# A change to a kernel

A Trainium2 kernel in raw Bass. Each change is traced through the code before it is run; then its result is given, and at the end why.

## The inputs

From the reference program:

~~~python
D_MODEL = 1024
BATCH = 1
SEQ = 512
DEPTH = 4
N_MIXERS = 4
EPS = 1e-6
CONV_WIDTH = 1024
CONV_K = 3
FOX_HEADS = 8
FOX_HEAD_DIM = 128
FOX_WIDTH = FOX_HEADS * FOX_HEAD_DIM
Q_BLOCK = 128
GDN_HEADS = 8
GDN_HEAD_DIM = 128
GDN_WIDTH = GDN_HEADS * GDN_HEAD_DIM
GDN_CONV_K = 4
GDN_CHUNK = 64
SWA_HEADS = 16
SWA_KV_HEADS = 4
SWA_GROUP = SWA_HEADS // SWA_KV_HEADS
SWA_HEAD_DIM = 64
SWA_WIDTH = SWA_HEADS * SWA_HEAD_DIM
SWA_KV_WIDTH = SWA_KV_HEADS * SWA_HEAD_DIM
WINDOW = 128
ROPE_THETA = 10000.0
N_CONV_LAYERS = (DEPTH + 3) // 4
N_FOX_LAYERS = (DEPTH + 2) // 4
N_GDN_LAYERS = (DEPTH + 1) // 4
N_SWA_LAYERS = DEPTH // 4
DEPTH_2 = 2
N_MIXERS_2 = 2
PLE_DIM = 256
D_FF = 4 * D_MODEL
HG_KDIM = 128
HG_HEADS = D_MODEL // HG_KDIM
HG_VDIM = D_MODEL // HG_HEADS
HG_QK = HG_HEADS * HG_KDIM
HG_V = HG_HEADS * HG_VDIM
HG_CHUNK = 64
N_HGRN = (DEPTH_2 + 1) // 2
MLA_HEADS = 16
MLA_Q_RANK = 384
MLA_KV_RANK = 256
MLA_NOPE = 128
MLA_ROPE = 64
MLA_V = 128
ROPE_BASE = 10000.0
def setup_inputs(seed=0):
    out = dict(first_inputs(seed))
    for name, value in second_inputs(seed + 1).items():
        if name != "x":
            out[name + "_2"] = value
    return out
def setup_inputs(seed=0):
    import zlib
    import numpy as np
    out = dict(_drawn_inputs(seed))
    spreads = {}
    factors = {'swa_sinks': 8.0, 'mla_q_norm_2': 5.824}
    for name, (base, spread) in spreads.items():
        noise = np.random.default_rng([zlib.crc32(name.encode()), seed]).standard_normal(out[name].shape)
        drawn = base * np.exp(spread * noise) if base else spread * noise
        out[name] = __import__('jax').numpy.asarray(drawn.astype(out[name].dtype))
    for name, factor in factors.items():
        out[name] = (out[name] * factor).astype(out[name].dtype)
    return out
~~~

## The kernel

This version passes the check below. Parts that the changes do not touch are left out, as marked.

~~~python
import math
from contextlib import ExitStack
import concourse.bass as bass
import numpy as np
from concourse import mybir
F32 = mybir.dt.float32
F32R = mybir.dt.float32r
I32 = mybir.dt.int32
ALU = mybir.AluOpType
ACT = mybir.ActivationFunctionType
AX = mybir.AxisListType
P = 128
S = 512
D = 1024
DT = D // P
EPS = 1e-6
NEG = -1.0e30
SLOTS = 4
AHEAD = SLOTS - 1
CH = 64
NCH = S // CH
H8 = 8
# ... lines 23 to 73 left out
def param_columns():
    at, cols = 0, {}
    for name, n in PARAMS:
        cols[name] = at
        at += n
    for name in HEAD_COLS:
        cols[name] = at
# ... lines 81 to 90 left out
FIRST_JOB = {}
N_JOBS = 0
for _name, _n in JOBS:
    FIRST_JOB[_name] = N_JOBS
# ... lines 95 to 123 left out
RAW = {"conv": (4, "norm_w", 0), "fox": (2, "norm_w", DT), "gdn": (2, "norm_w", 2 * DT), "swa": (2, "norm_w", 3 * DT),
# ... lines 125 to 134 left out
class Chain:
    def __init__(self, eng, sem):
        self.eng, self.sem, self.base, self.k = eng, sem, 0, 0
    def step(self, ins):
        ins.then_inc(self.sem, 1)
        self.k += 1
    def wait(self):
        self.eng.wait_ge(self.sem, self.base + self.k)
    def enter(self, i, per):
        self.entry = self.base + self.k
        self.base, self.k, self.per = self.entry + i * per, 0, per
# ... lines 146 to 150 left out
def hybrid_stack(nc, weights, x_t, p_t, consts, masks, params, positions, positions_2, sinks, out):
# ... lines 152 to 157 left out
    cols, n_params = param_columns()
    ctx = ExitStack()
    with ctx:
        def sb(name, shape, dt=F32):
            return ctx.enter_context(nc.sbuf_tensor(name, shape, dt))
# ... lines 163 to 167 left out
        def sem(name):
            if name not in sems:
                sems[name] = ctx.enter_context(nc.semaphore(name))
            return sems[name]
        K = Names()
        K.nc, K.sem, K.cols, K.out, K.weights, K.x_t, K.p_t, K.masks = nc, sem, cols, out, weights, x_t, p_t, masks
        K.consts_in, K.params_in, K.positions, K.positions_2, K.sinks_in = consts, params, positions, positions_2, sinks
        K.const, K.const_r = both("const", [P, n_const])
        K.param = sb("param", [P, n_params])
        K.sinks = sb("sink_rows", [P, 16])
        K.hg_cols = sb("hg_columns", [P, 2 * DT])
        K.raw = sb("weights_raw", [P, SLOTS, D])
        K.w_hi = sb("weights_high", [P, SLOTS, D], F32R)
        K.w_lo = sb("weights_low", [P, SLOTS, D], F32R)
        K.X = sb("residual", [P, DT, S])
        K.M = sb("mixed", [P, DT, S])
        K.act_hi = sb("activations_high", [P, 2 * DT, S], F32R)
        K.act_lo = sb("activations_low", [P, 2 * DT, S], F32R)
        K.ident_r = sb("ident_r", [P, P], F32R)
        K.mask_r = sb("mask_r", [P, 2 * P], F32R)
        K.sel_r = sb("select_rows", [P, 2, P], F32R)
        K.sq = sb("squares", [P, 2, S])
        K.rstd, K.rstd_r = both("rstd", [P, S])
        K.root, K.root_r = both("root", [P, S])
        K.y, K.y_r = both("to_split", [P, 2, S])
        K.work = sb("work", [P, WORK])
        K.ps = [ctx.enter_context(nc.psum_tensor(f"bank{k}", [P, S], F32)) for k in range(8)]
        K.job_sems = dict(raw=[sem(f"raw_full{k}") for k in range(SLOTS)], high=sem("weights_high_ready"),
                          low=sem("weights_low_ready"), done=sem("jobs_done"),
                          bank=[sem(f"bank_free{k}") for k in range(SLOTS)])
        def c(name, parts=P):
            a, w = const_cols[name]
            return K.const[0:parts, a:a + w]
        K.c = c
        K.col = lambda name, j: K.param[:, cols[name] + j:cols[name] + j + 1]
# ... lines 203 to 208 left out
        def _(sync):
# ... lines 210 to 236 left out
        def _(pool):
            pool.sem_inc(K.job_sems["low"], 2 * SLOTS)
            for k in (2, 6):
                pool.dma_start(K.X[:, k:k + 2, :], x_t[k * P:(k + 2) * P, :].rearrange("(t p) s -> p t s", p=P)) \
# ... lines 241 to 247 stand in the diff
        def _(act):
            e = Names()
# ... lines 250 to 257 left out
        def _(pe):
# ... lines 259 to 263 left out
        def _(dve):
            e = Names()
            e.eng, e.K, e.steps = dve, K, Chain(dve, sem("vector_steps"))
            for k in range(SLOTS):
                dve.sem_inc(K.job_sems["bank"][k], 1)
# ... lines 269 to 271 left out
def weight_high(e, c, i=None):
    js, s, off = e.K.job_sems, c % SLOTS, 0 if i is None else i
    e.eng.wait_ge(js["raw"][s], off * 16 + 16 * (c // SLOTS + 1))
    if c >= SLOTS:
        e.eng.wait_ge(js["done"], off * SLOTS + c - SLOTS + 1)
    e.K.nc.scalar.activation(e.K.w_hi[:, s, :], e.K.raw[:, s, :], ACT.Copy).then_inc(js["high"], 1)
# ... lines 278 to 282 left out
def weight_low(e, c, i=None):
    K, s, off = e.K, c % SLOTS, 0 if i is None else i
    e.eng.wait_ge(K.job_sems["high"], off * SLOTS + c + 1)
    for part in (slice(0, D // 2), slice(D // 2, D)):
        K.nc.gpsimd.tensor_tensor(K.w_lo[:, s, part], K.raw[:, s, part], K.w_hi[:, s, part].bitcast(F32),
                                  ALU.subtract).then_inc(K.job_sems["low"], 1)
def weights_low(e, first, end):
    trips = (end - first) // SLOTS
    with e.eng.Fori(0, trips) as i:
        for r in range(SLOTS):
            weight_low(e, first + r, i)
    for c in range(first + trips * SLOTS, end):
        weight_low(e, c)
# ... lines 296 to 298 left out
def bank_of(e, c):
    return e.K.ps[c % SLOTS]
def release(e, c):
    e.eng.sem_inc(e.K.job_sems["bank"][c % SLOTS], 1)
# ... lines 303 to 311 left out
    K, s = e.K, c % SLOTS
# ... lines 313 to 315 left out
        first, last = start and n == 0, stop and n == len(tiles) - 1
        K.nc.tensor.matmul(dst, wh, K.act_hi[:, t, :], start=first, stop=False)
        K.nc.tensor.matmul(dst, wh, K.act_lo[:, t, :], start=False, stop=False)
        ins = K.nc.tensor.matmul(dst, wl, K.act_hi[:, t, :], start=False, stop=last)
    return ins
A_TILES = list(range(DT))
B_TILES = list(range(DT, 2 * DT))
def job(e, c, i=None, tiles=A_TILES):
    for _ in job_parts(e, c, i, tiles):
# ... lines 325 to 336 left out
    K, (n, feats) = e.K, STAT_SIZE[stage]
# ... lines 338 to 347 left out
    K = e.K
    for _ in range(n):
# ... lines 350 to 352 left out
def stat_tensor(e, stage, fill=None):
    K, (n, _) = e.K, STAT_SIZE[stage]
# ... lines 355 to 357 left out
        first = FIRST_SQUARE[stage]
        e.eng.wait_ge(K.sem("square_used"), first + n - LATE_SQUARES)
        K.nc.tensor.matmul(K.ps[STAT_BANK][:, :], K.c("ones")[:, 0:P], K.root[:, :], start=True, stop=False) \
# ... lines 361 to 364 left out
            K.nc.tensor.matmul(K.ps[STAT_BANK][:, :], K.c("ones")[:, 0:P], K.sq[:, t % 2, :], start=False,
                               stop=t == first + n - 1).then_inc(K.sem("square_used"), 1)
# ... lines 367 to 371 left out
        K.nc.tensor.matmul(K.ps[STAT_BANK][:, :], K.c("ones")[:, 0:P], K.sq[:, t % 2, :],
                           start=k == 0, stop=k == n - 1).then_inc(K.sem("square_used"), 1)
    if n == DT:
        keep_busy(e, 4)
def inverse_root(e, out, tmp, src, bias=None):
    e.steps.step(e.K.nc.scalar.activation(tmp, src, ACT.Ln, bias=e.K.c("eps") if bias is None else bias))
    e.steps.wait()
    return e.K.nc.scalar.activation(out, tmp, ACT.Exp, scale=-0.5)
def root_scalar(e, stage, preload=True):
    K, (n, _) = e.K, STAT_SIZE[stage]
# ... lines 382 to 387 left out
    bias = K.c("eps_squared") if stage in ("hg", "mla_q", "mla_kv") else K.c("eps")
# ... lines 389 to 396 left out
    K, t = e.K, FIRST_SQUARE[stage] + k
# ... lines 398 to 401 left out
    K, t, v = e.K, FIRST_SQUARE[stage] + k, e.K.nc.vector
# ... lines 403 to 406 left out
        ins = v.tensor_tensor(total, total, sq, ALU.add)
    elif stage in MLA_SUMS:
        ins = v.scalar_tensor_tensor(total, K.root[:, :], EPS, sq, ALU.mult, ALU.add)
    else:
        ins = v.tensor_copy(total, sq)
# ... lines 412 to 415 left out
    K = e.K
# ... lines 417 to 430 left out
def raw_col(K, stage, k):
    _, name, first = RAW[stage]
# ... lines 433 to 437 left out
    K = e.K
# ... lines 439 to 442 left out
    K = e.K
# ... lines 444 to 456 left out
    K, (n, _) = e.K, STAT_SIZE[stage]
# ... lines 458 to 463 left out
    K.nc.tensor.matmul(K.ps[STAT_BANK][:, :], K.c("ones")[:, 0:P], total, start=True, stop=True) \
# ... lines 465 to 484 left out
def renorm_vector(e, stage, c, fix_at=4):
    K, v, order = e.K, e.K.nc.vector, list(RAW).index(stage)
# ... lines 487 to 513 left out
    c0 = FIRST_JOB[phase]
# ... lines 515 to 520 left out
HELD = DT - 1
class Begun:
    def __init__(self, e, phase, split, n):
        c0 = FIRST_JOB[phase]
        self.e, self.c0, self.split, self.n = e, c0, split, n
        self.parts = [job_parts(e, c0 + r, None, B_TILES) for r in range(n)]
    def by_tiles(self, early):
        for tiles in (range(early), range(early, HELD)):
            for parts in self.parts:
                for k in tiles:
                    split_wait(self.e, self.split, k + 1)
                    next(parts)
                    yield
    def chunks(self):
        for parts in self.parts:
            for k in range(HELD):
                split_wait(self.e, self.split, k + 1)
                next(parts)
                yield
# ... lines 540 to 546 left out
    c0 = FIRST_JOB[phase]
# ... lines 548 to 565 left out
    K, n, first = e.K, i * SLOTS + r, FIRST_SQUARE[stage]
# ... lines 567 to 570 left out
        step = "swa" if stage == "hg" else XSTEPS[XSTEPS.index(stage) - 1]
# ... lines 572 to 577 left out
    K, n, first = e.K, i * SLOTS + r, FIRST_SQUARE[stage]
# ... lines 579 to 583 left out
    K, c0, v, stage = e.K, FIRST_JOB[phase], e.K.nc.vector, SUMMED_BY[phase]
# ... lines 585 to 607 left out
    K, b = e.K, conv_buffers(e.K)
# ... lines 609 to 614 left out
    K, jobs = e.K, [job_parts(e, c + r, None, A_TILES, "opened") for r in range(4)]
# ... lines 616 to 630 left out
    c0 = FIRST_JOB["conv"]
# ... lines 632 to 642 left out
    b.c, b.z, b.u, b.t, b.taps = w[:, 0:512], w[:, 512:1024], w[:, 1024:1538], w[:, 1540:2052], w[:, 2052:2055]
# ... lines 644 to 646 left out
    K, b, c0 = e.K, conv_buffers(e.K), FIRST_JOB["conv"]
# ... lines 648 to 688 left out
                K.nc.scalar.activation(b.opened[0], bank_of(e, c0)[:, :], ACT.Copy).then_inc(K.job_sems["bank"][c0 % SLOTS], 1)
# ... lines 690 to 704 left out
    K, b, c0, v = e.K, conv_buffers(e.K), FIRST_JOB["conv"], e.K.nc.vector
# ... lines 706 to 771 left out
def evacuated(e, c, i=None):
    off = 0 if i is None else i
    e.eng.wait_ge(e.K.job_sems["bank"][c % SLOTS], off + c // SLOTS + 2)
# ... lines 775 to 799 left out
def fox_pe(e):
    K, b, nc, c0 = e.K, fox_buffers(e.K), e.K.nc, FIRST_JOB["fox"]
# ... lines 802 to 807 left out
    def head(i, more):
        fill = all_parts(*[job_parts(e, c0 + 3 + r, i) for r in range(4 if more else 1)])
# ... lines 810 to 828 left out
        def values():
# ... lines 830 to 838 left out
        for step, q, parts in ((scores, 1, 4), (transposed, 0, 2), (scores, 2, 3), (transposed, 1, 2),
                               (scores, 3, 4), (transposed, 2, 4), (transposed, 3, 2)):
# ... lines 841 to 852 left out
    begun = Begun(e, "fox_out", "fox_y", 4)
    head(H8 - 1, False)
    begun.finish()
def fox_act(e):
    K, b, nc, c0, cf = e.K, fox_buffers(e.K), e.K.nc, FIRST_JOB["fox"], FIRST_JOB["fox_f"]
    st = e.steps
# ... lines 859 to 866 left out
    nc.scalar.activation(b.e[0:H8, :], b.e[0:H8, :], ACT.Ln, bias=K.c("ones")[0:H8, 0:1]).then_inc(K.sem("fox_ln"), 1)
# ... lines 868 to 870 left out
    def head(i, more, first=False):
        for r in range(3):
            job_wait(e, c0 + r, i)
            nc.scalar.activation((b.q, b.k, b.v)[r], bank_of(e, c0 + r)[:, :], ACT.Copy,
                                 scale=P ** -0.5 if r == 0 else 1.0).then_inc(K.job_sems["bank"][(c0 + r) % SLOTS], 1)
            if first and r == 0:
                weight_high(e, c0 + 1 + AHEAD)
        if first:
            weight_high(e, c0 + 2 + AHEAD)
        weight_high(e, c0 + 3 + AHEAD, i)
        for q in range(QT):
            e.eng.wait_ge(K.sem("fox_nmax"), i * QT + q + 1)
            if q >= 2:
                e.eng.wait_ge(K.sem("fox_t_ready"), i * 5 + q)
            nc.scalar.activation(b.p[:, q % 2, 0:(q + 1) * P], K.ps[4 + q % 2][:, 0:(q + 1) * P], ACT.Exp,
                                 bias=b.nmax[:, q:q + 1], accum_out=b.sum[:, q:q + 1]).then_inc(K.sem("fox_e"), 1)
            if more and q >= 2:
                weight_high(e, c0 + q + 2 + AHEAD, i)
        job_wait(e, c0 + 3, i)
        nc.scalar.activation(b.z, bank_of(e, c0 + 3)[:, :], ACT.Silu).then_inc(K.job_sems["bank"][(c0 + 3) % SLOTS], 1)
        if not more:
            weight_high(e, FIRST_JOB["fox_out"] + AHEAD)
        y_pair_scalar(e, "fox_y", i)
        if more:
            weight_high(e, c0 + 6 + AHEAD, i)
# ... lines 896 to 900 left out
def fox_dve(e):
# ... lines 902 to 937 left out
    with e.eng.Fori(0, H8) as i:
# ... lines 939 to 967 left out
        v.tensor_tensor(K.y[:, 0, :], K.ps[OUT_BANK][:, :], b.z, ALU.mult).then_inc(K.sem("y_done"), 1)
        y_pair_vector(e, "fox_y", i)
        e.eng.sem_inc(K.sem("fox_o_used"), 1)
# ... lines 971 to 978 stand in the diff
        u = self.uses.index(use)
        b = u % len(self.banks)
        per_trip = len(range(b, len(self.uses), len(self.banks)))
        return u, b, u // len(self.banks), per_trip
    def bank(self, use):
        return self.e.K.ps[self.banks[self.find(use)[1]]]
    def begin(self):
        for f in self.free:
            self.e.eng.sem_inc(f, 1)
    def claim(self, use, i):
        _, b, k, per = self.find(use)
        self.e.eng.wait_ge(self.free[b], i * per + k + 1)
# ... lines 991 to 997 stand in the diff
        _, b, k, per = self.find(use)
        self.e.eng.wait_ge(self.free[b], i * per + k + 2)
def job_with_waits(e, c, i, tiles, split, skip=0):
    parts = job_parts(e, c, i, tiles)
# ... lines 1002 to 1010 left out
def job_parts(e, c, i=None, tiles=A_TILES, signal=None):
    K, s, dst = e.K, c % SLOTS, bank_of(e, c)[:, :]
    job_start(e, c, i, 1)
    for k, t in enumerate(tiles):
        if k == DT // 2:
            second_half(e, c, i)
        wh, wl = K.w_hi[:, s, k * P:(k + 1) * P], K.w_lo[:, s, k * P:(k + 1) * P]
        K.nc.tensor.matmul(dst, wh, K.act_hi[:, t, :], start=k == 0, stop=False)
        K.nc.tensor.matmul(dst, wh, K.act_lo[:, t, :], start=False, stop=False)
        ins = K.nc.tensor.matmul(dst, wl, K.act_hi[:, t, :], start=False, stop=k == len(tiles) - 1)
        if k == len(tiles) - 1:
            ins.then_inc(K.sem(signal) if signal else K.job_sems["done"], 1)
        yield ins
def take(parts, n):
    for _ in range(n):
        next(parts, None)
def all_parts(*gens):
    for g in gens:
        for part in g:
            yield part
GC = 128
NG = S // GC
# ... lines 1033 to 1039 stand in the diff
     b.sf, b.qkt, b.nwt, b.vn, b.st) = carve(
        K, (3, 516), (3, S), (3, S), (12,), (S,), (S,), (NG, 64), (NG, H8), (NG,), (NG,), (NG,), (NG,),
        (2,), (NG, 64), (NG, 64), (NG, 64), (NG, 64), (NG, 64), (NG, 64), (NG, GC), (NG, GC), (S,), (2, P), (2, P))
# ... lines 1043 to 1063 left out
def gdn_pe(e):
    K, b, nc, c0, mm = e.K, gdn_buffers(e.K), e.K.nc, FIRST_JOB["gdn"], e.K.nc.tensor.matmul
    ring = Ring(e, "gdn_aux", (4, 5, 6), GDN_USES)
    ident, ones = K.c("ident"), K.c("ones")[:, 0:P]
    raw_opening(e, "gdn", FIRST_JOB["gdn_ba"])
    keys, values = job_parts(e, c0 + 1), job_parts(e, c0 + 2)
    for k in range(DT):
        split_wait(e, "gdn_h", k + 1)
# ... lines 1072 to 1097 stand in the diff
            for c in range(NG):
                for n in parts:
# ... lines 1100 to 1102 left out
        def token_major(use, part):
            ring.claim(use, i)
            settle(e)
# ... lines 1106 to 1112 stand in the diff
            ring.claim(use, i)
            ring.written(mm(bank(use)[:, :], sel, rows, start=True, stop=True))
        take(fill, 1)
        e.eng.wait_ge(K.sem("gdn_normed"), i * 2 + 2)
        def products(use, rhs):
            ring.claim(use, i)
            settle(e)
            for c in range(NG):
# ... lines 1121 to 1127 stand in the diff
                ring.wait_read(f"dt{l - 1}", i)
            ring.claim(f"w{l}", i)
# ... lines 1130 to 1188 left out
        e.eng.wait_ge(K.sem("gdn_o_free"), i + 1)
        ring.claim("kst", i)
        ring.wait_read("wt", i)
        O = K.ps[7]
        for c in range(NG):
# ... lines 1194 to 1203 left out
            if c < NG - 1:
# ... lines 1205 to 1207 left out
                else:
                    ring.written(ins)
            ins = mm(block(O, c), vn, b.qkt[:, c, :], start=c == 0, stop=c == NG - 1, skip_group_check=True)
            if c < NG - 1:
# ... lines 1212 to 1232 stand in the diff
    head(H8 - 1, False)
    begun.finish()
def gdn_act(e):
# ... lines 1236 to 1238 left out
    def step(ins):
        st.step(ins)
        st.wait()
    cb = FIRST_JOB["gdn_ba"]
    one = K.c("ones")[:, 0:1]
# ... lines 1244 to 1252 stand in the diff
        e.eng.wait_ge(K.sem("gdn_conv"), j * 3 + part + 1)
        act(b.x[:, part, :], b.t[:, part, :], ACT.Silu).then_inc(K.sem("gdn_silu"), 1)
        e.eng.wait_ge(K.sem("gdn_silu"), j * 3 + part + 1)
        if i is None:
            act(b.t[:, part, :], b.x[:, part, :], ACT.Square).then_inc(K.sem("gdn_square"), 1)
        else:
            step(act(b.t[:, part, :], b.x[:, part, :], ACT.Square))
            act(b.sum_hi[part], b.t[:, part, :], ACT.Copy).then_inc(K.sem("gdn_square"), 1)
    def roots(i=None):
# ... lines 1262 to 1272 stand in the diff
        act(at(K.act_hi, i + DT), b.o, ACT.Copy).then_inc(K.sem("split_high_done"), 1)
    weight_high(e, cb + AHEAD)
    root_scalar(e, "gdn")
# ... lines 1276 to 1284 left out
    act(beta, beta, ACT.Exp, scale=-1.0).then_inc(K.sem("gdn_beta"), 1)
    take(h, 1)
    e.eng.wait_ge(K.sem("gdn_dt"), 1)
    step(act(b.eg[32:40, :], b.eg[32:40, :], ACT.Exp))
    act(b.eg[32:40, :], b.eg[32:40, :], ACT.Ln, bias=one[32:40, :]).then_inc(K.sem("gdn_ln"), 1)
    take(h, 1)
# ... lines 1291 to 1328 stand in the diff
            if more and l == 4:
                weight_high(e, c0 + 5 + AHEAD, i)
            if more and l == 5:
                fetch(1, i)
        ring.wait("w6", i)
# ... lines 1334 to 1336 left out
        ring.wait("wt", i)
# ... lines 1338 to 1348 left out
        square = act(b.r, K.ps[7][:, :], ACT.Square, scale=P ** -0.5)
        if more:
# ... lines 1351 to 1366 stand in the diff
    head(H8 - 1, False, False)
    y_high(H8 - 1)
    swa_angles_act(e)
# ... lines 1370 to 1382 stand in the diff
        tt(b.o, b.o, b.z, ALU.mult).then_inc(K.sem("y_done"), 1)
        e.eng.wait_ge(K.sem("split_high_done"), i + FIRST_SPLIT["gdn_y"] + 1)
        tt(at(K.act_lo, i + DT), b.o, at(K.act_hi, i + DT).bitcast(F32), ALU.subtract).then_inc(K.sem("split_done"), 1)
# ... lines 1386 to 1388 left out
def gdn_dve(e):
# ... lines 1390 to 1392 left out
    gates, tmp, gated = b.gates, b.tmp, slice(32, 40)
# ... lines 1394 to 1404 left out
    def step(ins):
        st.step(ins)
        st.wait()
    n_sel = const_at("gdn_sel")
    def across(a):
# ... lines 1410 to 1421 stand in the diff
            for n in range(1, 4):
                ins = v.scalar_tensor_tensor(t, u[:, n:n + S], b.taps[:, 4 * part + n:4 * part + n + 1], t,
                                             ALU.mult, ALU.add)
                if n < 3:
                    step(ins)
                else:
                    ins.then_inc(K.sem("gdn_conv"), 1)
                yield
    def normalize(i=None):
        j = 0 if i is None else i + 1
        for part in range(2):
# ... lines 1433 to 1447 stand in the diff
    v.scalar_tensor_tensor(eg, x, -1.0, x, ALU.mult, ALU.min).then_inc(K.sem("gdn_dt"), 1)
# ... lines 1449 to 1451 left out
    st.step(v.memset(b.row1.bitcast(F32), 0.0))
# ... lines 1453 to 1491 stand in the diff
        if not first:
# ... lines 1493 to 1557 left out
        for c in range(NG):
# ... lines 1559 to 1571 left out
            if c < NG - 1:
                if c:
                    e.eng.wait_ge(K.sem("gdn_k_ready"), i * 2 + c)
                else:
                    ring.wait("kst", i)
# ... lines 1577 to 1585 left out
                if c == NG - 2:
                    e.eng.wait_ge(K.sem("gdn_state"), i * 3 + NG - 1)
                    e.eng.sem_inc(ring.free[ring.find("kst")[1]], 1)
# ... lines 1589 to 1592 left out
    with e.eng.Fori(0, H8 - 2) as k:
        st.enter(k, GDN_STEPS)
        head(k + 1, True)
        st.leave(H8 - 2)
# ... lines 1597 to 1603 stand in the diff
    v.tensor_tensor(b.o, b.o, b.r, ALU.mult).then_inc(K.sem("y_done"), 1)
    e.eng.wait_ge(K.sem("split_high_done"), split)
    v.tensor_tensor(K.act_lo[:, last + DT, :], b.o, K.act_hi[:, last + DT, :].bitcast(F32),
                    ALU.subtract).then_inc(K.sem("split_done"), 1)
# ... lines 1608 to 1615 left out
    def step(ins):
        e.steps.step(ins)
        e.steps.wait()
# ... lines 1619 to 1663 left out
def swa_pe(e):
# ... lines 1665 to 1686 left out
    ahead = job_parts(e, cq + 1)
# ... lines 1688 to 1695 left out
    begun = Begun(e, "swa_out", "swa_y", 4)
# ... lines 1697 to 1758 left out
def swa_act(e):
# ... lines 1760 to 1772 left out
    for t in range(SWA_STEPS):
# ... lines 1774 to 1779 left out
        for half in range(2):
# ... lines 1781 to 1786 left out
            act(b.es[:, 4 * half:4 * half + 4], b.nmax[:, 4 * half:4 * half + 4], ACT.Exp,
                bias=K.sinks[:, 2 * t + half:2 * t + half + 1]).then_inc(K.sem("swa_e"), 1)
# ... lines 1789 to 1809 left out
    def step(ins):
        st.step(ins)
        st.wait()
# ... lines 1813 to 1962 left out
HG_ORDER = [list(range(NG)), list(range(NG))[::-1]]
# ... lines 1964 to 2094 left out
    def head(i, more, jobs):
        if more:
            gates(i)
            weight_high(e, c0 + 6 + AHEAD, i)
            logs(i)
        else:
            e.eng.wait_ge(K.sem("hg_decayed"), 2 * H8)
            gate_silu(0)
            y_pair_scalar(e, "hg_y", 0)
            weight_high(e, c0 + 6 + AHEAD, i)
            gate_silu(1)
            weight_high(e, c0 + 7 + AHEAD, i)
        for d in range(2):
            ring.wait(f"ke{d}", i)
            ring.read(f"ke{d}", act((b.ke0, b.ke1)[d], by_block(ring.bank(f"ke{d}")[:, :]), ACT.Copy))
        if more:
            decays(i)
            evacuate(2, b.q, P ** -0.5, i)
            weight_high(e, c0 + 7 + AHEAD, i)
            to_ends(i)
        else:
            y_pair_scalar(e, "hg_y", 1)
            nc.scalar.preload_act_table_set("natural_log_exp_and_others")
        e.eng.wait_ge(K.sem("hg_o"), i + 1)
        act(b.r, K.ps[7][:, :], ACT.Square, scale=P ** -0.5).then_inc(K.sem("hg_o_square"), 1)
        if more:
            weight_high(e, c0 + 8 + AHEAD, i)
        ring.wait("o_norm", i)
        ring.read("o_norm", act(b.r, ring.bank("o_norm")[:, :], ACT.Ln, bias=K.c("eps")))
        ring.wait_read("o_norm", i)
        act(b.r, b.r, ACT.Exp, scale=-0.5).then_inc(K.sem("hg_o_rstd"), 1)
        if more:
            evacuate(3, b.v, 1.0, i)
            weight_high(e, c0 + 9 + AHEAD, i)
        else:
            weight_high(e, c0 + 8 + AHEAD, i)
            weight_high(e, c0 + 9 + AHEAD, i)
# ... lines 2132 to 2162 left out
def hg_dve(e):
    K, b, nc, c0, st, v = e.K, hg_buffers(e.K), e.K.nc, FIRST_JOB["hg"], e.steps, e.K.nc.vector
    ring = Ring(e, "hg_aux", (4, 5, 6), HG_USES)
    def step(ins):
        st.step(ins)
        st.wait()
# ... lines 2169 to 2205 left out
    def decays(i=None):
# ... lines 2207 to 2211 left out
        for d in range(2):
            g, eg = b.g[:, d, :], b.eg[:, d, :]
# ... lines 2214 to 2230 left out
    def head(i, more):
# ... lines 2232 to 2238 left out
        def scale(a, d, half):
# ... lines 2240 to 2259 left out
        for d in range(2):
            order, S_ = HG_ORDER[d], (b.st0, b.st1)[d]
# ... lines 2262 to 2418 left out
def ple_pe(e, name):
    ring, nth, layer = Ring(e, "ple_aux", (4, 5, 6), PLE_USES), NTH_PLE[name], name[-1]
    c0, gate = FIRST_JOB[name + "_proj"], FIRST_JOB[name + "_gate"]
# ... lines 2422 to 2450 left out
def ple_act(e, name, layer):
    K, act, nth = e.K, e.K.nc.scalar.activation, NTH_PLE[name]
    ring = Ring(e, "ple_aux", (4, 5, 6), PLE_USES)
    gate = FIRST_JOB[name + "_gate"]
# ... lines 2455 to 2491 left out
def ple_dve(e, name, layer):
    K, v, nth = e.K, e.K.nc.vector, NTH_PLE[name]
    ring = Ring(e, "ple_aux", (4, 5, 6), PLE_USES)
    gate = FIRST_JOB[name + "_gate"]
# ... lines 2496 to 2524 left out
ROPE_ROT = ["key"] + [f"rot{k}{s}" for k in range(4) for s in range(2)]
def mla_angles(K):
    return [K.work[:, k * S:(k + 1) * S] for k in (12, 13, 16, 17, 18)]
# ... lines 2528 to 2536 stand in the diff
                    "t02", "t12", "t03", "s13", "t13", "o0", "o1"]
def mla_buffers(K):
# ... lines 2539 to 2543 left out
    free = slice(2 * DT - 3, 2 * DT - 1)
# ... lines 2545 to 2558 left out
def mla_pe(e):
# ... lines 2560 to 2566 stand in the diff
    job(e, c0 + 5)
# ... lines 2568 to 2574 left out
    def done(k):
        e.eng.wait_ge(second.ready, k + 1)
        e.eng.sem_inc(K.job_sems["done"], 1)
# ... lines 2578 to 2622 left out
def mla_pair_pe(e, b, ring, ident, trip, c, i, s):
# ... lines 2624 to 2638 left out
    for what in MLA_ORDER[4:]:
# ... lines 2640 to 2642 left out
        if what[0] == "s":
            if q == 0:
                ring.wait_read(f"k{h}_{s}", trip)
# ... lines 2646 to 2658 left out
        else:
            for last, cut in ((2, slice(0, 3 * P)), (3, slice(3 * P, S))):
                ring.wait_read(f"t{h}{last}_{s}", trip)
# ... lines 2662 to 2665 left out
        ring.written(ins)
# ... lines 2667 to 2673 stand in the diff
        act(K.M[:, r, :], bank_of(e, c0 + r)[:, :], ACT.Copy).then_inc(bank, 1)
# ... lines 2675 to 2692 left out
    for k in range(4):
        second.wait("second", k)
        act(mla_turned(b, 2 * k), bank_of(e, c0 + k)[:, :], ACT.Copy, scale=scale).then_inc(K.job_sems["bank"][(c0 + k) % SLOTS], 1)
# ... lines 2696 to 2706 left out
    for part, out in ((0, "mla_outa"), (1, "mla_outb")):
        c0 = FIRST_JOB[("mla_a", "mla_b")[part]]
        with e.eng.Fori(0, 2) as i:
            for s in range(2):
# ... lines 2711 to 2728 left out
                act(mla_flat(b.v_tok, 0), bank_of(e, c + 1)[:, :], ACT.Copy).then_inc(K.job_sems["bank"][(c + 1) % SLOTS], 1)
                for what in MLA_SCALAR_ORDER:
                    use, h, q = f"{what}_{s}", int(what[1]), int(what[-1])
                    if what[0] == "s":
                        e.eng.wait_ge(K.sem(f"mla_max{h}"), trip * 8 + s * 4 + q + 1)
                        if q >= 2:
                            ring.wait(f"t{h}{q - 2}_{s}", trip)
# ... lines 2736 to 2749 left out
    take(post_act(e, "mla", "mlp1_h", 0, mlp_col(K, 1), "mlp1"), DT)
# ... lines 2751 to 2757 stand in the diff
        st.wait()
# ... lines 2759 to 2769 left out
    v.tensor_tensor(b.k_raw, bank_of(e, c0 + 5)[:, :], K.rstd[:, :], ALU.mult).then_inc(K.job_sems["bank"][(c0 + 5) % SLOTS], 1)
    rot.wait("key", 0)
    rot.read("key", v.tensor_tensor(b.rot, rot.bank("key")[:, :], b.sin, ALU.mult))
    step(v.tensor_tensor(b.k_raw, b.k_raw, b.cos, ALU.mult))
    rot.wait_read("key", 0)
# ... lines 2775 to 2865 left out
def weight_jobs(w):
# ... lines 2867 to 2872 left out
    gdn = w["gdn_w_in"][0]
# ... lines 2874 to 2956 left out
~~~

## The check

Each version is built for the chip and then run in the instruction-level simulator with its race detector on. The run must end, and the outputs must be finite and agree with the reference within bounds. A version can fail by a data race, a semaphore race, a deadlock, NaN or inf, wrong values, a read of memory that it has not written, or a refusal by the build. The simulator fills memory that was never written with NaN and refuses most reads of bytes that still belong to an earlier tile.

## Change 1, to the kernel above

~~~diff
--- before.py
+++ after.py
@@ -241,7 +241,7 @@
                     .then_inc(sem(f"x_in{k // 2}"), 16)
             e = Names()
             e.eng, e.K = pool, K
-            weights_low(e, 0, FIRST_JOB["gdn"] + AHEAD + 3)
+            weights_low(e, 0, FIRST_JOB["gdn"] + AHEAD + 1)
             gdn_pool(e)
             weights_low(e, FIRST_JOB["gdn_out"] + AHEAD + 1, N_JOBS)
         @block.scalar
@@ -971,8 +971,9 @@
         st.leave(H8)
     out_residual_dve(e, "fox_out")
 class Ring:
-    def __init__(self, e, name, banks, uses):
+    def __init__(self, e, name, banks, uses, order=None):
         self.e, self.banks, self.uses = e, banks, list(uses)
+        self.order = list(order or uses)
         self.ready = e.K.sem(name + "_ready")
         self.free = [e.K.sem(f"{name}_free{b}") for b in banks]
     def find(self, use):
@@ -991,7 +992,7 @@
     def written(self, ins):
         ins.then_inc(self.ready, 1)
     def wait(self, use, i):
-        self.e.eng.wait_ge(self.ready, i * len(self.uses) + self.find(use)[0] + 1)
+        self.e.eng.wait_ge(self.ready, i * len(self.uses) + self.order.index(use) + 1)
     def read(self, use, ins):
         ins.then_inc(self.free[self.find(use)[1]], 1)
     def wait_read(self, use, i):
@@ -1033,7 +1034,9 @@
 GDN_LEVELS = range(1, 5)
 GDN_USES = (["gi", "beta", "grow", "gram"]
             + ["w1", "dt1", "kt", "w2", "dt2", "qk", "w3", "dt3", "w4", "dt4", "vt"]
-            + ["w5", "dt5", "ds5", "w6", "ds6", "wt", "u", "kst", "o_norm"])
+            + ["w5", "dt5", "ds5", "w6", "ds6", "wt", "u", "kst"])
+GDN_FIRST_SUM = (5, 6)
+GDN_EARLY = (2, 3)
 def gdn_buffers(K):
     b = Names()
     (b.u, b.t, b.x, b.taps, b.bg, b.eg, b.tok, b.f1, b.hb, b.hg, b.hf, b.egl, b.ea, b.umc, b.u0, b.u1, b.s, b.tt, b.w,
@@ -1072,26 +1075,35 @@
         next(keys)
         if k < 4:
             next(values)
+    take(values, DT)
     e.eng.wait_ge(K.sem("gdn_gates"), 1)
     settle(e)
     for c in range(NG):
         ins = nc.tensor.transpose(K.ps[4][:, c * CH:(c + 1) * CH], block(b.bg, c)[0:CH, :], ident[0:CH, 0:CH])
     ins.then_inc(K.sem("gdn_gates_t"), 1)
-    take(values, DT)
+    def first_norm_sum(part):
+        e.eng.wait_ge(K.sem("gdn_square"), part + 1)
+        mm(K.ps[GDN_FIRST_SUM[part]][:, :], ones, b.t[:, part, :], start=True, stop=True).then_inc(K.sem("gdn_norm_sum"), 1)
     def norm_sum(part, j, c):
-        e.eng.wait_ge(K.sem("gdn_square"), j * 2 + part + 1)
-        mm(bank_of(e, c)[:, :], ones, b.t[:, part, :], start=True, stop=True).then_inc(K.sem("gdn_norm_sum"), 1)
-    def norm_sum_rounded(part, j, c):
         e.eng.wait_ge(K.sem("gdn_low"), (j - 1) * 3 + part + 1)
         bank = bank_of(e, c)[:, :]
         mm(bank, b.ones_r, b.sum_hi[part], start=True, stop=False)
         mm(bank, b.ones_r, b.sum_lo[part], start=False, stop=True).then_inc(K.sem("gdn_norm_sum"), 1)
-    gate = job_parts(e, c0 + 3)
-    for part in range(2):
-        norm_sum(part, 0, c0 + part)
-        take(gate, 4)
+    def output_sum(i):
+        e.eng.wait_ge(K.sem("gdn_low"), i * 3 + 3)
+        e.eng.wait_ge(K.sem("gdn_o_square"), 2 * i + 2)
+        mm(K.ps[7][:, :], b.ones_r, b.sum_hi[0], start=True, stop=False)
+        mm(K.ps[7][:, :], b.ones_r, b.sum_lo[1], start=False, stop=True).then_inc(K.sem("gdn_norm_sum"), 1)
+    def next_jobs(i):
+        return all_parts(*[job_parts(e, c0 + 4 + r, i) for r in range(4)])
+    take(job_parts(e, c0 + 3), DT)
+    first_norm_sum(0)
+    ahead = next_jobs(0)
+    take(ahead, GDN_EARLY[0])
+    first_norm_sum(1)
+    take(ahead, GDN_EARLY[1])
     e.eng.wait_ge(K.sem("gdn_begin"), 1)
-    def head(i, more):
+    def head(i, more, fill=None):
         def bank(use):
             return ring.bank(use)
         def halves(use, lhs, rhs, parts=(0, 1)):
@@ -1106,7 +1118,9 @@
             for c in range(NG):
                 ins = nc.tensor.transpose(block(bank(use), c), block(b.x[:, part, :], c), ident)
             ring.written(ins)
-        fill = all_parts(*[job_parts(e, c0 + 4 + r, i) for r in range(4)]) if more else begun.chunks()
+        first = fill is not None
+        if not first:
+            fill = next_jobs(i) if more else begun.chunks()
         e.eng.wait_ge(K.sem("gdn_head"), i + 1)
         settle(e)
         for use, sel, rows in (("gi", b.sel_b, b.row1), ("beta", b.sel_a, b.row1), ("grow", b.sel_a, b.row2)):
@@ -1121,7 +1135,9 @@
                 ins = mm(block(bank(use), c), block(b.x[:, 1, :], c), block(b.x[:, rhs, :], c), start=True, stop=True)
             ring.written(ins)
         products("gram", 1)
-        take(fill, 6)
+        if not first:
+            output_sum(i + -1)
+        take(fill, 7)
         for l in GDN_LEVELS:
             e.eng.wait_ge(K.sem("gdn_um"), i * 5 + l)
             if l > 1:
@@ -1212,21 +1228,14 @@
                 take(fill, 1)
             if more and c == NG - 2:
                 for part in range(2):
-                    norm_sum_rounded(part, i + 1, c0 + 4 + part)
+                    norm_sum(part, i + 1, c0 + 4 + part)
         ins.then_inc(K.sem("gdn_o"), 1)
-        if more:
-            take(fill, 32)
-            e.eng.wait_ge(K.sem("gdn_low"), i * 3 + 3)
-            ring.claim("o_norm", i)
-            mm(bank("o_norm")[:, :], b.ones_r, b.sum_hi[0], start=True, stop=False)
-            ring.written(mm(bank("o_norm")[:, :], b.ones_r, b.sum_lo[0], start=False, stop=True))
-            return
-        take(fill, 3)
-        e.eng.wait_ge(K.sem("gdn_o_square"), i + 1)
-        ring.claim("o_norm", i)
-        ring.written(mm(bank("o_norm")[:, :], ones, b.r, start=True, stop=True))
+        if not more:
+            take(fill, 3)
+            e.eng.wait_ge(K.sem("gdn_o_square"), 2 * i + 2)
+            mm(K.ps[7][:, :], ones, b.r, start=True, stop=True).then_inc(K.sem("gdn_norm_sum"), 1)
         take(fill, 32)
-    head(0, True)
+    head(0, True, ahead)
     with e.eng.Fori(0, H8 - 2) as k:
         head(k + 1, True)
     begun = Begun(e, "gdn_out", "gdn_y", 4)
@@ -1244,9 +1253,12 @@
     def fetch(r, i=None):
         j, c = (0, c0 + r) if i is None else (i + 1, c0 + 4 + r)
         job_wait(e, c, i)
+        if i is None and r < 2:
+            act(b.t[:, r, :], bank_of(e, c)[:, :], ACT.Copy, scale=K.col("gdn_w_conv", 4 * r + 3)) \
+                .then_inc(K.sem("gdn_fetched"), 1)
         act(b.u[:, r, 3:515], bank_of(e, c)[:, :], ACT.Copy).then_inc(K.sem("gdn_fetched"), 1)
-        if r == 2:
-            e.eng.wait_ge(K.sem("gdn_fetched"), j * 3 + 3)
+        if i is None or r == 2:
+            e.eng.wait_ge(K.sem("gdn_fetched"), 2 * r + 2 if i is None and r < 2 else j * 3 + 5)
             release(e, c)
     def silu(part, i=None):
         j = 0 if i is None else i + 1
@@ -1262,11 +1274,18 @@
         j, c = (0, c0) if i is None else (i + 1, c0 + 4)
         nc.scalar.preload_act_table_set("natural_log_exp_and_others")
         for part in range(2):
-            e.eng.wait_ge(K.sem("gdn_norm_sum"), j * 2 + part + 1)
-            act(b.t[:, part, :], bank_of(e, c + part)[:, :], ACT.Ln, bias=K.c("eps")) \
-                .then_inc(K.job_sems["bank"][(c + part) % SLOTS], 1)
+            e.eng.wait_ge(K.sem("gdn_norm_sum"), part + 1 if i is None else j * 3 + part)
+            if i is None:
+                act(b.t[:, part, :], K.ps[GDN_FIRST_SUM[part]][:, :], ACT.Ln, bias=K.c("eps")) \
+                    .then_inc(ring.free[1 + part], 1)
+            else:
+                act(b.t[:, part, :], bank_of(e, c + part)[:, :], ACT.Ln, bias=K.c("eps")) \
+                    .then_inc(K.job_sems["bank"][(c + part) % SLOTS], 1)
         for part in range(2):
-            evacuated(e, c + part, i)
+            if i is None:
+                e.eng.wait_ge(ring.free[1 + part], 1)
+            else:
+                evacuated(e, c + part, i)
             act(b.t[:, part, :], b.t[:, part, :], ACT.Exp, scale=-0.5).then_inc(K.sem("gdn_rstd"), 1)
     def y_high(i):
         e.eng.wait_ge(K.sem("y_done"), i + FIRST_SPLIT["gdn_y"] + 1)
@@ -1291,38 +1310,47 @@
     fetch(0)
     weight_high(e, c0 + AHEAD)
     fetch(1)
+    weight_high(e, c0 + 1 + AHEAD)
     e.eng.wait_ge(K.sem("gdn_gates"), 1)
     st.step(act(b.eg[32:40, :], b.bg[32:40, :], ACT.Exp))
+    fetch(2)
     st.step(act(b.row1[0:H8, :], b.bg[0:H8, :], ACT.Copy))
     st.step(act(b.part[32:40, :], b.bg[32:40, :], ACT.Copy))
+    e.eng.wait_ge(K.sem("gdn_tok_in"), 1)
+    act(b.f1, b.tok[:, :, 32:40], ACT.Exp).then_inc(K.sem("gdn_f1_e"), 1)
+    nc.scalar.preload_act_table_set("silu_and_others")
+    silu(0)
     step(act(b.row1[64:72, :], b.bg[32:40, :], ACT.Copy))
     e.eng.sem_inc(K.sem("gdn_eg"), 1)
-    e.eng.wait_ge(K.sem("gdn_tok_in"), 1)
-    act(b.f1, b.tok[:, :, 32:40], ACT.Exp).then_inc(K.sem("gdn_f1_e"), 1)
-    weight_high(e, c0 + 1 + AHEAD)
-    silu(0)
-    act(b.row2[0:H8, :], b.eg[32:40, :], ACT.Copy).then_inc(K.sem("gdn_eg"), 1)
-    fetch(2)
-    weight_high(e, c0 + 2 + AHEAD)
     silu(1)
     roots()
+    weight_high(e, c0 + 2 + AHEAD)
+    def output_root(i, sums_after=0):
+        e.eng.wait_ge(K.sem("gdn_norm_sum"), i * 3 + 3 + sums_after)
+        step(act(b.r, K.ps[7][:, :], ACT.Ln, bias=K.c("eps")))
+        e.eng.sem_inc(K.sem("gdn_o_free"), 1)
+        act(b.r, b.r, ACT.Exp, scale=-0.5).then_inc(K.sem("gdn_o_rstd"), 1)
     def head(i, first, more):
         ring.wait_read("gi", i)
         act(b.dt, b.dt, ACT.Exp).then_inc(K.sem("gdn_decay"), 1)
         if not first:
-            y_high(i + -1)
+            output_root(i + -1, 2)
         for l in range(1, 6):
             ring.wait(f"w{l}", i)
             ring.read(f"w{l}", act(b.w, by_chunk(ring.bank(f"w{l}")[:, 0:NG * CH]), ACT.Copy))
             if l == 1:
                 weight_high(e, c0 + 3 + AHEAD, i)
+                if more:
+                    fetch(0, i)
+            if l == 2:
+                if not first:
+                    y_high(i + -1)
                 job_wait(e, c0 + 3, i)
                 act(b.z, bank_of(e, c0 + 3)[:, :], ACT.Copy).then_inc(K.job_sems["bank"][(c0 + 3) % SLOTS], 1)
-            if l == 2 and not more:
-                weight_high(e, FIRST_JOB["gdn_out"] + AHEAD)
-            if more and l == 2:
-                fetch(0, i)
-                weight_high(e, c0 + 4 + AHEAD, i)
+                if more:
+                    weight_high(e, c0 + 4 + AHEAD, i)
+                else:
+                    weight_high(e, FIRST_JOB["gdn_out"] + AHEAD)
             if l == 3:
                 e.eng.wait_ge(K.sem("gdn_conv"), i * 3 + 3)
                 act(b.x[:, 2, :], b.t[:, 2, :], ACT.Silu).then_inc(K.sem("gdn_silu"), 1)
@@ -1351,16 +1379,13 @@
             step(square)
             square = act(b.sum_hi[0], b.r, ACT.Copy)
         square.then_inc(K.sem("gdn_o_square"), 1)
-        act(b.o, K.ps[7][:, :], ACT.Copy, scale=K.col("gdn_norm_w", 0)).then_inc(K.sem("gdn_o_free"), 1)
+        act(b.o, K.ps[7][:, :], ACT.Copy, scale=K.col("gdn_norm_w", 0)).then_inc(K.sem("gdn_o_square"), 1)
         if not more:
             nc.scalar.preload_act_table_set("natural_log_exp_and_others")
-        ring.wait("o_norm", i)
-        ring.read("o_norm", act(b.r, ring.bank("o_norm")[:, :], ACT.Ln, bias=K.c("eps")))
-        ring.wait_read("o_norm", i)
-        act(b.r, b.r, ACT.Exp, scale=-0.5).then_inc(K.sem("gdn_o_rstd"), 1)
+            output_root(i)
     head(0, True, True)
     with e.eng.Fori(0, H8 - 2) as k:
-        st.enter(k, 3)
+        st.enter(k, 4)
         head(k + 1, False, True)
         st.leave(H8 - 2)
     fetch_positions(e, K.positions, 0, K.root[:, :])
@@ -1370,13 +1395,15 @@
 def gdn_pool(e):
     K, b, nc, c0 = e.K, gdn_buffers(e.K), e.K.nc, FIRST_JOB["gdn"]
     tt = nc.gpsimd.tensor_tensor
+    e.eng.wait_ge(K.sem("gdn_conv"), 2)
+    for r in range(1, 3):
+        weight_low(e, c0 + AHEAD + r)
     def head(i, more):
         for r in range(4 if more else 2):
             weight_low(e, c0 + 3 + AHEAD + r, i)
         if not more:
             return
         e.eng.wait_ge(K.sem("gdn_o_rstd"), i + 1)
-        e.eng.wait_ge(K.sem("gdn_o_free"), i + 2)
         tt(b.o, b.o, b.r, ALU.mult).then_inc(K.sem("gdn_scaled"), 1)
         e.eng.wait_ge(K.sem("gdn_z"), i + 1)
         e.eng.wait_ge(K.sem("gdn_scaled"), i + 1)
@@ -1410,12 +1437,23 @@
         return a.unsqueeze(2).broadcast_to([P, NG, P])
     def each(name, parts=slice(0, P)):
         return K.c(name)[parts, 0:CH].unsqueeze(1).broadcast_to([parts.stop - parts.start, NG, CH])
+    def first_convolution(part):
+        u, t = b.u[:, part, :], b.t[:, part, :]
+        e.eng.wait_ge(K.sem("gdn_fetched"), 2 * part + 2)
+        for n in range(3):
+            ins = v.scalar_tensor_tensor(t, u[:, n:n + S], b.taps[:, 4 * part + n:4 * part + n + 1], t,
+                                         ALU.mult, ALU.add)
+            if n < 2:
+                step(ins)
+            else:
+                ins.then_inc(K.sem("gdn_conv"), 1)
+            yield
     def convolutions(j, parts):
         if 0 in parts:
             step(v.tensor_copy(b.taps, K.param[:, bass.ds(j * 12 + K.cols["gdn_w_conv"], 12)]))
             yield
         for part in parts:
-            e.eng.wait_ge(K.sem("gdn_fetched"), j * 3 + part + 1)
+            e.eng.wait_ge(K.sem("gdn_fetched"), j * 3 + part + 3)
             u, t = b.u[:, part, :], b.t[:, part, :]
             step(v.tensor_scalar(t, u[:, 0:S], b.taps[:, 4 * part:4 * part + 1], None, ALU.mult))
             yield
@@ -1433,15 +1471,20 @@
             e.eng.wait_ge(K.sem("gdn_rstd"), j * 2 + part + 1)
             v.scalar_tensor_tensor(b.x[:, part, :], b.x[:, part, :], P ** -0.5 if part == 0 else 1.0, b.t[:, part, :],
                                    ALU.mult, ALU.mult).then_inc(K.sem("gdn_normed"), 1)
-    def select(j):
+    def select_rows(j):
         st.step(v.tensor_copy(b.sel_a, K.const[:, bass.ds(j + n_sel, 1)].broadcast_to([P, P])))
         st.step(v.tensor_copy(b.sel_b, K.const[:, bass.ds(j + n_sel + H8, 1)].broadcast_to([P, P])))
+    def select_columns(j):
         st.step(v.tensor_copy(b.hb.unsqueeze(2), b.tok[:, :, bass.ds(j, 1)]))
         st.step(v.tensor_copy(b.hg.unsqueeze(2), b.tok[:, :, bass.ds(j + 32, 1)]))
-        step(v.tensor_copy(b.hf.unsqueeze(2), b.f1[:, :, bass.ds(j, 1)]))
+        st.step(v.tensor_copy(b.hf.unsqueeze(2), b.f1[:, :, bass.ds(j, 1)]))
+    def select(j):
+        select_rows(j)
+        select_columns(j)
+        st.wait()
         e.eng.sem_inc(K.sem("gdn_head"), 1)
     x, eg, g = b.r[gated, :], b.eg[gated, :], gates[gated, :]
-    first = convolutions(0, (0, 1))
+    query, key = first_convolution(0), first_convolution(1)
     job_wait(e, cb)
     step(v.tensor_scalar(x, bank_of(e, cb)[gated, :], K.col("gdn_dt_bias", 0)[gated, :], None, ALU.add))
     take(renorm, 1)
@@ -1453,39 +1496,41 @@
     take(renorm, DT)
     e.eng.wait_ge(K.sem("gdn_beta"), 1)
     release(e, cb)
-    take(first, 5)
     e.eng.wait_ge(K.sem("gdn_ln"), 1)
     step(v.tensor_tensor(x, x, eg, ALU.add))
     step(v.tensor_scalar(x, x, b.ea[gated, 0:1], -1.0, ALU.mult, ALU.mult))
     step(v.tensor_tensor_scan(g, tmp[gated, :], x, 0.0, ALU.mult, ALU.add))
     v.tensor_copy(b.bg[0:CH, :], gates[0:CH, :]).then_inc(K.sem("gdn_gates"), 1)
-    take(first, 1)
+    step(v.tensor_copy(b.taps, K.param[:, K.cols["gdn_w_conv"]:K.cols["gdn_w_conv"] + 12]))
+    take(query, 1)
     e.eng.wait_ge(K.sem("gdn_gates_t"), 1)
     v.tensor_copy(b.tok, by_chunk(K.ps[4][:, 0:NG * CH])).then_inc(K.sem("gdn_tok_in"), 1)
-    take(first, 3)
+    take(query, 2)
+    take(key, 3)
+    select_rows(0)
+    e.eng.wait_ge(K.sem("gdn_f1_e"), 1)
+    step(v.tensor_tensor(b.f1, b.f1, b.tok[:, :, 0:H8], ALU.mult))
+    e.eng.wait_ge(K.sem("gdn_tok_in"), 1)
+    select_columns(0)
     e.eng.wait_ge(K.sem("gdn_eg"), 1)
-    st.wait()
     st.step(v.tensor_tensor(b.row1[32:40, :], gates[0:H8, :], b.row1[0:H8, :].bitcast(F32), ALU.subtract))
     st.step(v.tensor_tensor(b.row1[96:104, :], g, b.part[gated, :].bitcast(F32), ALU.subtract))
     st.wait()
+    st.step(v.tensor_copy(b.row2[0:H8, :], eg))
     step(v.tensor_copy(b.part[gated, :], eg))
-    st.step(v.tensor_tensor(b.row2[32:40, :], eg, b.part[gated, :].bitcast(F32), ALU.subtract))
-    e.eng.wait_ge(K.sem("gdn_f1_e"), 1)
-    st.step(v.tensor_tensor(b.f1, b.f1, b.tok[:, :, 0:H8], ALU.mult))
-    st.wait()
-    e.eng.wait_ge(K.sem("gdn_eg"), 2)
-    ring.begin()
+    step(v.tensor_tensor(b.row2[32:40, :], eg, b.part[gated, :].bitcast(F32), ALU.subtract))
+    e.eng.sem_inc(ring.free[0], 1)
     e.eng.sem_inc(K.sem("gdn_o_free"), 1)
     e.eng.sem_inc(K.sem("gdn_begin"), 1)
-    select(0)
+    e.eng.sem_inc(K.sem("gdn_head"), 1)
     normalize()
     def square_low(part, i):
         e.eng.wait_ge(K.sem("gdn_square"), i * 2 + part + 3)
         v.tensor_tensor(b.sum_lo[part], b.t[:, part, :], b.sum_hi[part].bitcast(F32), ALU.subtract) \
             .then_inc(K.sem("gdn_low"), 1)
     def output_low(i):
-        e.eng.wait_ge(K.sem("gdn_o_square"), i + 1)
-        v.tensor_tensor(b.sum_lo[0], b.r, b.sum_hi[0].bitcast(F32), ALU.subtract).then_inc(K.sem("gdn_low"), 1)
+        e.eng.wait_ge(K.sem("gdn_o_square"), 2 * i + 1)
+        v.tensor_tensor(b.sum_lo[1], b.r, b.sum_hi[0].bitcast(F32), ALU.subtract).then_inc(K.sem("gdn_low"), 1)
     def head(i, more, first=False):
         conv_v, conv = convolutions(i, (2,)), convolutions(i + 1, (0, 1)) if more else swa_angles(e)
         take(conv_v, 2)
@@ -1597,7 +1642,7 @@
     e.eng.sem_inc(K.sem("position_room"), 1)
     head(H8 - 1, False)
     last, split = H8 - 1, FIRST_SPLIT["gdn_y"] + H8
-    e.eng.wait_ge(K.sem("gdn_o_free"), H8 + 1)
+    e.eng.wait_ge(K.sem("gdn_o_square"), 2 * H8)
     e.eng.wait_ge(K.sem("gdn_z"), H8)
     step(v.tensor_tensor(b.o, b.o, b.z, ALU.mult))
     e.eng.wait_ge(K.sem("gdn_o_rstd"), H8)
@@ -2528,9 +2573,12 @@
 def mla_rope_rings(e):
     return Ring(e, "mla_rope", (4,), ["second"]), Ring(e, "mla_rot", (6, 5), ROPE_ROT)
 def mla_uses():
+    return [f"{u}_{s}" for s in range(2) for u in MLA_BANK_ORDER]
+def mla_written():
     return [f"{u}_{s}" for s in range(2) for u in MLA_ORDER]
 MLA_ORDER = ["n1", "k0", "k1", "v23", "s00", "s10", "s01", "s11", "t00", "s02", "t10", "s12", "s03",
              "t01", "t11", "s13", "t02", "t12", "t03", "o0", "t13", "o1"]
+MLA_BANK_ORDER = MLA_ORDER[:-3] + ["t13", "o0", "o1"]
 MLA_SCALAR_ORDER = ["s00", "s10", "s01", "s11", "t00", "t10", "s02", "s12", "t01", "s03",
                     "t11", "t02", "s13", "t12", "t03", "o0", "t13", "o1"]
 MLA_VECTOR_ORDER = ["k0", "k1", "s00", "s10", "t00", "s01", "s11", "t10", "t01", "s02", "t11", "s12", "s03",
@@ -2560,7 +2608,7 @@
     K, b, nc, mm, c0 = e.K, mla_buffers(e.K), e.K.nc, e.K.nc.tensor.matmul, FIRST_JOB["mla_in"]
     ident = K.c("ident")
     second, rot = mla_rope_rings(e)
-    ring = Ring(e, "mla_aux", (4, 5, 6, 7), mla_uses())
+    ring = Ring(e, "mla_aux", (4, 5, 6, 7), mla_uses(), mla_written())
     raw_quad(e, c0, "mla_h", "mla")
     job(e, c0 + 4)
     stat_sum(e, "mla_q")
@@ -2667,7 +2715,7 @@
 def mla_act(e):
     K, b, act, c0 = e.K, mla_buffers(e.K), e.K.nc.scalar.activation, FIRST_JOB["mla_in"]
     second, rot = mla_rope_rings(e)
-    ring = Ring(e, "mla_aux", (4, 5, 6, 7), mla_uses())
+    ring = Ring(e, "mla_aux", (4, 5, 6, 7), mla_uses(), mla_written())
     scale = (128 + 64) ** -0.5
     def take_out(r):
         bank = K.job_sems["bank"][(c0 + r) % SLOTS]
@@ -2751,7 +2799,7 @@
 def mla_dve(e):
     K, b, v, st, c0 = e.K, mla_buffers(e.K), e.K.nc.vector, e.steps, FIRST_JOB["mla_in"]
     second, rot = mla_rope_rings(e)
-    ring = Ring(e, "mla_aux", (4, 5, 6, 7), mla_uses())
+    ring = Ring(e, "mla_aux", (4, 5, 6, 7), mla_uses(), mla_written())
     scale = (128 + 64) ** -0.5
     def step(ins):
         st.step(ins)
~~~

### Trace

1. Hunks in diff order.
- Pool prologue: `weights_low` ends at `gdn + AHEAD + 1` rather than `+ 3`.
- `Ring`: an `order` for `wait`; the banks still follow `uses`.
- `GDN_USES`: `o_norm` goes; `GDN_FIRST_SUM = (5, 6)` and `GDN_EARLY = (2, 3)` are new.
- `gdn_pe` opening: `values` finishes earlier, the first norm sums go to banks 5 and 6, five units of the next jobs run early.
- PE head: `output_sum(i + -1)` into bank 7 after `gram`; `take(fill, 6)` becomes `take(fill, 7)`; the tail shrinks.
- `gdn_act` `fetch`, `roots`, opening and head: counts of `gdn_fetched`, `gdn_norm_sum`, `ring.free`; `y_high(i + -1)` moves from before the level loop to `l == 2`.
- `gdn_act` tail: `gdn_o_square` twice per head; `st.enter(k, 4)`.
- `gdn_pool`: two `weight_low` calls after `gdn_conv` 2; the `gdn_o_free` wait goes.
- `gdn_dve`: `first_convolution`, split `select`, `row2` copied on Vector, `sum_lo[1]` in `output_low`, a last wait on `gdn_o_square`.
- MLA: bank order apart from written order.

2. Pool prologue. Jobs up to c0+3 are lowered first, then c0+4 and c0+5 after `gdn_conv` 2. Could that wait block itself? `gdn_conv` 2 needs `fetch(0)` and `fetch(1)`, so jobs c0 and c0+1, whose low weights are already made. The early units on PE use c0+4 only after job c0+3. It closes.

3. `gdn_fetched`. The first head gives 1,2 for r=0, 3,4 for r=1, 5 for r=2. `first_convolution` waits 2*part+2 = 2 and 4. `convolutions` waits j*3+part+3: 5 for j=0 part 2, 6 for j=1 part 0, 8 for j=1 part 2. The release wait is j*3+5 = 8 at j=1. All agree. The Scalar copy scaled by column 4*r+3 writes tap 3 into `b.t`, and `for n in range(3)` adds taps 0 to 2; the same four terms, in another order.

4. `gdn_norm_sum`. First sums: 1, 2. Head 0: 3, 4. `output_sum(0)`: 5. Head 1: 6, 7; then 8. `roots` waits j*3+part: 3, 4 at j=1 and 6, 7 at j=2. `output_root(i-1, 2)` waits 5 at head 1 and 23 at head 7. Last sum: 2 + 14 + 7 + 1 = 24, and `output_root(7)` waits 24. It closes.

5. Bank 7. PE may overwrite it in `output_sum` only after Scalar's two reads: `gdn_o_square` 2*i+2 covers the second, the copy into `b.o`. The next O accumulation waits `gdn_o_free` i+1, which is 1 from Vector and then one per `output_root`. Ordered. Pool's lost `gdn_o_free` wait is covered because `gdn_o_rstd` follows the sum, which followed the `b.o` copy.

6. `sum_lo[1]`. Could `output_low` overwrite it under the earlier norm sum? `gdn_o` comes from a later matmul than that norm sum, and the Trainium skill's TensorE page says matmuls complete in program order. Scalar squares after `gdn_o`, and Vector waits `gdn_o_square` 2*i+1. Ordered.

7. Ring. 4 + 11 + 8 = 23 uses, so the banks hold 8, 8 and 7 per trip; `find` computes `per_trip` from the list. `free[0]` starts with Vector's increment, `free[1]` and `free[2]` with the `Ln` reads of banks 5 and 6. `beta` and `grow` cannot claim before those. Closed.

8. Vector opening. `gdn_eg` now has one increment after a waited step, so `row1` and `part` are complete when read. `row2[0:H8]` from `eg` is a single-input copy from partition 32 to 0, and `row2[32:40]` has both inputs at 32. `hf` reads `f1` after a waited step. `select` still has five steps, so the trip count is kept; Scalar's steps rise by the one in `output_root`, 3 to 4.

9. Fill in heads 0 to 6. Head 0: 5 early + 1 + 7 = 13 units, so job c0+4 and five units of c0+5; those weights are made before `head`. Trips 1 to 6: 1 + 7 = 8 units, all of job c0+4, whose weights were raised in the previous trip. Does Scalar's `fetch(0, i)` at `l == 1` wait on a unit that PE cannot reach? PE has already written `w1` by then, and the eighth unit stands before it, so it does not.

10. Fill in head 7. Here `fill = begun.chunks()`. That generator does, for the first job, `for k in range(HELD)` with HELD = 7: `split_wait(self.e, self.split, k + 1)` then `next(parts)`. `take(fill, 1)` resumes it once and `take(fill, 7)` seven times: k = 0 to 6 of the first job, then k = 0 of the second, so the head's seventh unit does `split_wait(..., 7)`. The old `take(fill, 6)`, after the same `take(fill, 1)`, stopped at k = 6. What produces the seventh gdn_y split? The tile for k = 6 is `B_TILES[6]` = DT+6, written by `act(at(K.act_hi, i + DT), b.o, ACT.Copy)` in `y_high(6)`; Pool's `split_done` for it waits `split_high_done` of that copy.

11. Where does `y_high(6)` run? Only `y_high(i + -1)` in Scalar's `head(7, False, False)`, under `if l == 2:`, after `ring.wait(f"w{l}", i)` for l = 1 and l = 2. On PE, `take(fill, 7)` stands before `for l in GDN_LEVELS`, whose first trip claims and writes `w1`. So PE waits for split 7, Pool waits for Scalar's `y_high(6)`, and Scalar waits for PE's `w1`.

12. Can another path open the cycle? `split_wait`'s body is left out, but tile DT+6 has no other printed writer: `y_high(H8 - 1)` after the head writes DT+7. The old `y_high` stood before the level loop, so 7 was met; the move to `l == 2` closes the cycle. PE issues in order, so `w1` cannot pass the wait.

13. MLA. `MLA_BANK_ORDER` only swaps `o0` and `t13`; `wait` follows the written order, while claims and reads follow the bank order on all three engines. 44 uses on four banks, 11 each. Nothing found.

14. Forecast: the counts of heads 0 to 6 agree as far as printed. The fault met first is in head 7: PE's seventh `begun` unit needs head 6's output, which Scalar splits only after `w2`, behind PE's wait. It depends on no timing, so a deadlock is expected.

Verdict before the run: it deadlocks (chance of passing: 5 in 100).

### Result

The version deadlocked.

~~~text
DeadlockException: Deadlock detected!
simulate(): machine quiescent with 23 timeline(s) still parked — deadlock:
  core 0 I-1030: parked on SemWait { wait: SyncWait { sync_type: semaphore, id: 147, ant_name: Some("gdn_aux_ready"), wait_mode: sem_ge_imm, wait_value: Some(166), wait_reg: None }, receive_overhead_ns: 8 }
  core 0 I-13160: parked on SemWait { wait: SyncWait { sync_type: semaphore, id: 147, ant_name: Some("gdn_aux_ready"), wait_mode: sem_ge_imm, wait_value: Some(167), wait_reg: None }, receive_overhead_ns: 7 }
  core 0 I-17088: parked on SemWait { wait: SyncWait { sync_type: semaphore, id: 105, ant_name: Some("weights_low_ready"), wait_mode: sem_ge_reg, wait_value: None, wait_reg: Some("SP_tmp_76") }, receive_overhead_ns: 0 }
[cut]
~~~

## Trying a fix

Steps 10 to 12 found this. With 23 uses a trip, head 7 starts at 161, so `gdn_aux_ready` 166 is `w1` and 167 `dt1`: PE never wrote `w1`. The list is cut. `y_high(6)` must precede Scalar's wait for `w1`; cutting a `fill` unit could leave another before `w2`.

~~~diff
--- before.py
+++ after.py
@@ -1336,4 +1336,6 @@
         if not first:
             output_root(i + -1, 2)
+            if not more:
+                y_high(i + -1)
         for l in range(1, 6):
             ring.wait(f"w{l}", i)
@@ -1344,5 +1346,5 @@
                     fetch(0, i)
             if l == 2:
-                if not first:
+                if more and not first:
                     y_high(i + -1)
                 job_wait(e, c0 + 3, i)
~~~

In head 7 PE raises `gdn_norm_sum` to 23 before `take(fill, 7)`. Scalar can then run `output_root(6, 2)`, Pool can form `b.o`, and `y_high(6)` splits it without needing `w1`. Each head still splits once, before `b.z` is overwritten, and no step is added. Heads 0 to 6 keep their order. The remaining risk is the unreached tail of head 7 and all later phases, MLA's new bank order included, where a race or wrong values could have been hidden. Chance of passing: 82 in 100.

The patched version passed the check.

The run confirms that the order before the level loop cures head 7; the patched version was not run on a chip. It gives up only that head's deferral of `y_high(6)`, so Scalar waits for Pool before copying `w1`. "`y_high(6)` must precede" holds only while seven `begun.chunks()` units stay before `w1`. Taking six in head 7 would not mend it, since `take(fill, 1)` comes first and the seventh unit still stands before `w1`; that cutting one "could leave another before `w2`" is a guess at left-out lines.

## Why change 1 failed

The deciding rule is the code's: an engine issues in order past these waits, so what PE waits for ahead of a write must not come from an engine that first waits for that write. Before the change, `y_high` ahead of the level loop kept to it. A chip would hang too, since the cycle is made of the kernel's own semaphores (not run).

The trace in hindsight. Steps 10 and 11 decided it.

Step 12 rested on the left-out `split_wait` body and said so; the patched version keeps the seven units and moves only the split of head 6's output, and its pass supports that reading. The patched version keeps `fetch(0, i)` at `l == 1`, and the simulator run shows that it does not starve. It also keeps the semaphore counts of steps 3 to 8 and the bank order of step 13. No second fault showed.

To carry over. When a change takes more filler work before a write, or moves the producer of that filler's input later, check that each wait in the filler can be met before that write. Do so in every trip, and separately in a trip where the filler is another generator, as in the last one here.
